# Splitting the last two modulation vectors' loads between the stage and the side slots, with their sums, gate steps and row scaling rescheduled

A Trainium2 kernel in raw Bass, reviewed for correctness before it was run.

## The reference

~~~python
import math
import jax, jax.numpy as jnp
from jax import lax
import numpy as np
D_MODEL = 1024
BATCH = 1
SEQ = 1024
DEPTH = 2
N_A_LAYERS = DEPTH // 2
N_B_LAYERS = DEPTH - N_A_LAYERS
M_HEADS = 4
M_V_DIM = D_MODEL // M_HEADS
M_QK_DIM = M_V_DIM // 2
M_CHUNK = 128
GATE_CAP = 15.0
M_IN_DIM = 2 * M_HEADS * M_QK_DIM + 2 * D_MODEL + 2 * M_HEADS
A_HEADS = 16
A_KV_HEADS = 4
A_GROUP = A_HEADS // A_KV_HEADS
A_HEAD_DIM = 64
WINDOW = 128
ROPE_DIM = A_HEAD_DIM // 4
ROPE_THETA = 500000.0
D_FF = 4 * D_MODEL
DEEPNORM_ALPHA = (2 * DEPTH) ** 0.25
DEEPNORM_BETA = (8 * DEPTH) ** -0.25
LN_EPS = 1e-5
RMS_EPS = 1e-6
N_MOD = 6
kernel_name = "yoco_mlstm_swa_sink_hybrid"
F32 = jnp.float32
def layer_norm(x, g, b):
    xf = x.astype(F32)
    mu = jnp.mean(xf, axis=-1, keepdims=True)
    var = jnp.mean(jnp.square(xf - mu), axis=-1, keepdims=True)
    y = (xf - mu) * lax.rsqrt(var + LN_EPS)
    return (y * g.astype(F32) + b.astype(F32)).astype(x.dtype)
def modulate(x, shift, scale):
    return x * (1 + scale) + shift
def rope_partial(x, pos):
    half = ROPE_DIM // 2
    inv_freq = ROPE_THETA ** (-jnp.arange(half, dtype=F32) / half)
    ang = pos.astype(F32)[..., None] * inv_freq
    cos = jnp.cos(ang)[:, :, None, :]
    sin = jnp.sin(ang)[:, :, None, :]
    xr = x[..., :ROPE_DIM].astype(F32)
    x1, x2 = xr[..., :half], xr[..., half:]
    rot = jnp.concatenate([x1 * cos - x2 * sin, x2 * cos + x1 * sin], axis=-1).astype(x.dtype)
    return jnp.concatenate([rot, x[..., ROPE_DIM:]], axis=-1)
def mlstm_mixer(u, w_in, b_gates, norm_w, w_out):
    B, S, _ = u.shape
    H, L, dk, dv = M_HEADS, M_CHUNK, M_QK_DIM, M_V_DIM
    nq = H * dk
    proj = u @ w_in
    q, k, v, o, gi, gf = jnp.split(
        proj, [nq, 2 * nq, 2 * nq + D_MODEL, 2 * nq + 2 * D_MODEL, 2 * nq + 2 * D_MODEL + H], axis=-1)
    gates = (jnp.concatenate([gi, gf], axis=-1) + b_gates).astype(F32)
    gates = GATE_CAP * jnp.tanh(gates / GATE_CAP)
    log_i = gates[..., :H]
    log_f = jax.nn.log_sigmoid(gates[..., H:])
    nc = S // L
    def to_chunks(t, d):
        return t.astype(F32).reshape(B, nc, L, H, d).transpose(1, 0, 3, 2, 4)
    def gate_chunks(t):
        return t.reshape(B, nc, L, H).transpose(1, 0, 3, 2)
    qc = to_chunks(q, dk)
    kc = to_chunks(k, dk) / math.sqrt(dk)
    vc = to_chunks(v, dv)
    lic, lfc = gate_chunks(log_i), gate_chunks(log_f)
    causal = jnp.tril(jnp.ones((L, L), dtype=bool))
    def step(carry, inp):
        C, n, m = carry
        qb, kb, vb, li, lf = inp
        bcum = jnp.cumsum(lf, axis=-1)
        dmat = bcum[..., :, None] - bcum[..., None, :] + li[..., None, :]
        dmat = jnp.where(causal, dmat, -jnp.inf)
        inter = bcum + m[..., None]
        m_t = jnp.maximum(inter, jnp.max(dmat, axis=-1))
        w_intra = jnp.exp(dmat - m_t[..., None])
        w_inter = jnp.exp(inter - m_t)
        s_qk = jnp.einsum('bhtd,bhsd->bhts', qb, kb) * w_intra
        num = (w_inter[..., None] * jnp.einsum('bhvd,bhtd->bhtv', C, qb)
               + jnp.einsum('bhts,bhsv->bhtv', s_qk, vb))
        den = w_inter * jnp.einsum('bhd,bhtd->bht', n, qb) + jnp.sum(s_qk, axis=-1)
        h = num / jnp.maximum(jnp.abs(den), jnp.exp(-m_t))[..., None]
        b_last = bcum[..., -1]
        d_end = b_last[..., None] - bcum + li
        m_new = jnp.maximum(b_last + m, jnp.max(d_end, axis=-1))
        w_state = jnp.exp(d_end - m_new[..., None])
        decay = jnp.exp(b_last + m - m_new)
        C_new = decay[..., None, None] * C + jnp.einsum('bhs,bhsv,bhsd->bhvd', w_state, vb, kb)
        n_new = decay[..., None] * n + jnp.einsum('bhs,bhsd->bhd', w_state, kb)
        return (C_new, n_new, m_new), h
    init = (jnp.zeros((B, H, dv, dk), F32), jnp.zeros((B, H, dk), F32), jnp.zeros((B, H), F32))
    _, hs = lax.scan(step, init, (qc, kc, vc, lic, lfc))
    hs = hs * lax.rsqrt(jnp.mean(jnp.square(hs), axis=-1, keepdims=True) + RMS_EPS)
    hs = hs.transpose(1, 0, 3, 2, 4).reshape(B, S, H * dv)
    hs = hs * norm_w.astype(F32) * jax.nn.sigmoid(o.astype(F32))
    return hs.astype(u.dtype) @ w_out
def swa_sink_attention(q, k, v, sinks):
    B, S = q.shape[:2]
    L = WINDOW
    nb = S // L
    qb = q.reshape(B, nb, L, A_KV_HEADS, A_GROUP, A_HEAD_DIM)
    def band(t):
        tb = t.reshape(B, nb, L, A_KV_HEADS, A_HEAD_DIM)
        prev = jnp.pad(tb[:, :-1], ((0, 0), (1, 0), (0, 0), (0, 0), (0, 0)))
        return jnp.concatenate([prev, tb], axis=2)
    kb, vb = band(k), band(v)
    scores = jnp.einsum('bnqkgd,bnskd->bnkgqs', qb, kb).astype(F32) / math.sqrt(A_HEAD_DIM)
    qi = jnp.arange(L)[:, None]
    sj = jnp.arange(2 * L)[None, :]
    in_window = (sj > qi) & (sj <= qi + L)
    blk = jnp.arange(nb)[:, None, None]
    mask = in_window[None] & ((blk > 0) | (sj[None] >= L))
    scores = jnp.where(mask[None, :, None, None], scores, -jnp.inf)
    sink = sinks.astype(F32).reshape(A_KV_HEADS, A_GROUP)[None, None, :, :, None, None]
    mx = jnp.maximum(jnp.max(scores, axis=-1, keepdims=True), sink)
    e = jnp.exp(scores - mx)
    probs = e / (jnp.sum(e, axis=-1, keepdims=True) + jnp.exp(sink - mx))
    out = jnp.einsum('bnkgqs,bnskd->bnqkgd', probs.astype(v.dtype), vb)
    return out.reshape(B, S, A_HEADS * A_HEAD_DIM)
def setup_inputs(seed: int = 0) -> dict:
    key = jax.random.key(seed)
    ks = jax.random.split(key, 24)
    nrm = jax.random.normal
    D = D_MODEL
    kv_dim = A_KV_HEADS * A_HEAD_DIM
    x = nrm(ks[0], (BATCH, SEQ, D), F32)
    c = nrm(ks[1], (BATCH, D), F32)
    offsets = jax.random.randint(ks[2], (BATCH, 1), 0, 1024, dtype=jnp.int32)
    positions = offsets + jnp.arange(SEQ, dtype=jnp.int32)[None, :]
    ada_w = nrm(ks[3], (DEPTH, D, N_MOD * D), F32) * (0.1 * D ** -0.5)
    ada_b = nrm(ks[4], (DEPTH, N_MOD * D), F32) * 0.01
    kv_ada_w = nrm(ks[5], (D, 2 * D), F32) * (0.1 * D ** -0.5)
    kv_ada_b = nrm(ks[6], (2 * D,), F32) * 0.01
    a_w_in = nrm(ks[7], (N_A_LAYERS, D, M_IN_DIM), F32) * D ** -0.5
    b_i = nrm(ks[8], (N_A_LAYERS, M_HEADS), F32) * 0.01
    b_f = jnp.linspace(3.0, 6.0, M_HEADS, dtype=F32)[None, :] + nrm(ks[9], (N_A_LAYERS, M_HEADS), F32) * 0.01
    a_b_gates = jnp.concatenate([b_i, b_f], axis=-1)
    a_norm_w = 1.0 + 0.02 * nrm(ks[10], (N_A_LAYERS, D), F32)
    a_w_out = nrm(ks[11], (N_A_LAYERS, D, D), F32) * (D ** -0.5 * DEEPNORM_BETA)
    w_k = nrm(ks[12], (D, kv_dim), F32) * D ** -0.5
    w_v = nrm(ks[13], (D, kv_dim), F32) * (D ** -0.5 * DEEPNORM_BETA)
    w_kv = jnp.concatenate([w_k, w_v], axis=-1)
    b_w_q = nrm(ks[14], (N_B_LAYERS, D, A_HEADS * A_HEAD_DIM), F32) * D ** -0.5
    b_sinks = nrm(ks[15], (N_B_LAYERS, A_HEADS), F32) * 0.5
    b_w_o = nrm(ks[16], (N_B_LAYERS, A_HEADS * A_HEAD_DIM, D), F32) * ((A_HEADS * A_HEAD_DIM) ** -0.5 * DEEPNORM_BETA)
    mlp_w_up = nrm(ks[17], (DEPTH, D, D_FF), F32) * D ** -0.5
    mlp_w_down = nrm(ks[18], (DEPTH, D_FF, D), F32) * (D_FF ** -0.5 * DEEPNORM_BETA)
    ln_g = 1.0 + 0.02 * nrm(ks[19], (2 * DEPTH, D), F32)
    ln_b = 0.02 * nrm(ks[20], (2 * DEPTH, D), F32)
    return {"x": x, "c": c, "positions": positions, "ada_w": ada_w, "ada_b": ada_b,
            "kv_ada_w": kv_ada_w, "kv_ada_b": kv_ada_b, "a_w_in": a_w_in, "a_b_gates": a_b_gates,
            "a_norm_w": a_norm_w, "a_w_out": a_w_out, "w_kv": w_kv, "b_w_q": b_w_q,
            "b_sinks": b_sinks, "b_w_o": b_w_o, "mlp_w_up": mlp_w_up, "mlp_w_down": mlp_w_down,
            "ln_g": ln_g, "ln_b": ln_b}
def reference(x, c, positions, ada_w, ada_b, kv_ada_w, kv_ada_b, a_w_in, a_b_gates, a_norm_w,
              a_w_out, w_kv, b_w_q, b_sinks, b_w_o, mlp_w_up, mlp_w_down, ln_g, ln_b):
    B, S, _ = x.shape
    kv_dim = A_KV_HEADS * A_HEAD_DIM
    cs = jax.nn.silu(c)
    h = x
    k_sh = v_sh = None
    for layer in range(DEPTH):
        if layer == N_A_LAYERS:
            kv_mod = (cs @ kv_ada_w + kv_ada_b)[:, None, :]
            kv_shift, kv_scale = jnp.split(kv_mod, 2, axis=-1)
            kv = modulate(h, kv_shift, kv_scale) @ w_kv
            k_sh = rope_partial(kv[..., :kv_dim].reshape(B, S, A_KV_HEADS, A_HEAD_DIM), positions)
            v_sh = kv[..., kv_dim:].reshape(B, S, A_KV_HEADS, A_HEAD_DIM)
        mod = (cs @ ada_w[layer] + ada_b[layer])[:, None, :]
        sh_m, sc_m, g_m, sh_f, sc_f, g_f = jnp.split(mod, N_MOD, axis=-1)
        u = modulate(h, sh_m, sc_m)
        if layer < N_A_LAYERS:
            y = mlstm_mixer(u, a_w_in[layer], a_b_gates[layer], a_norm_w[layer], a_w_out[layer])
        else:
            j = layer - N_A_LAYERS
            q = rope_partial((u @ b_w_q[j]).reshape(B, S, A_HEADS, A_HEAD_DIM), positions)
            y = swa_sink_attention(q, k_sh, v_sh, b_sinks[j]) @ b_w_o[j]
        h = layer_norm(DEEPNORM_ALPHA * h + (1 + g_m) * y, ln_g[2 * layer], ln_b[2 * layer])
        u = modulate(h, sh_f, sc_f)
        y = jnp.square(jax.nn.relu(u @ mlp_w_up[layer])) @ mlp_w_down[layer]
        h = layer_norm(DEEPNORM_ALPHA * h + (1 + g_f) * y, ln_g[2 * layer + 1], ln_b[2 * layer + 1])
    return h
_drawn_inputs = setup_inputs
def setup_inputs(seed=0):
    import zlib
    import numpy as np
    out = dict(_drawn_inputs(seed))
    spreads = {}
    factors = {'ada_b': 4.497,
     'kv_ada_w': 4.989,
     'kv_ada_b': 30.505,
     'a_norm_w': 26.567,
     'b_sinks': 38.656}
    for name, (base, spread) in spreads.items():
        noise = np.random.default_rng([zlib.crc32(name.encode()), seed]).standard_normal(out[name].shape)
        drawn = base * np.exp(spread * noise) if base else spread * noise
        out[name] = __import__('jax').numpy.asarray(drawn.astype(out[name].dtype))
    for name, factor in factors.items():
        out[name] = (out[name] * factor).astype(out[name].dtype)
    return out
~~~

## The kernel before

This version passed the check below.

Parts that the change does not touch are left out, as marked.

~~~python
import math
from contextlib import ExitStack
import numpy as np
import concourse.bass as bass
from concourse import mybir
F32 = mybir.dt.float32
F32R = mybir.dt.float32r
I32 = mybir.dt.int32
ALU = mybir.AluOpType
ACT = mybir.ActivationFunctionType
P = 128
S = 1024
D = 1024
DFF = 4 * D
T = S // P
K = D // P
HALF = 512
H = 4
DV = D // H
HC = H * T
AH = 16
UNITS = AH // 4 * T
PAIRS = UNITS // 2
HD = 64
GROUP = 4
ROT = HD // 4
RH = ROT // 2
THETA = 500000.0
CAP = 15.0
ALPHA = 4.0 ** 0.25
LN_EPS = 1e-5
RMS_EPS = 1e-6
MASKED = -3.0e38
ROUNDER = 1.5 * 2.0 ** 23
TWO_PI = (6.28125, 1.9350051879882812e-3, 3.0199159819733e-7)
PI_IN = 3.1415925
SC_M0, SH_M0, G_M0, SH_F0, SC_F0, G_F0, SH_KV, SC_KV, SH_M1, SC_M1, G_M1, SH_F1, SC_F1, G_F1 = range(14)
NVEC = 14
SUMMED = [SC_M0, SH_F0, SC_F0, SH_KV, SC_KV, SH_M1, SC_M1, G_M1, G_F1, SH_F1, SC_F1]
SUM_NUMBER = {v: n for n, v in enumerate(SUMMED)}
SUM_BANK = {v: 6 + n % 2 for n, v in enumerate(SUMMED[1:8])} | {SH_F1: 7, SC_F1: 7}
IN_GATE_ROW = (SC_F0, SC_KV, SC_M1, G_F1)
SUMMED_BEFORE = {SH_KV: SH_F0, SC_KV: SC_F0, SH_M1: SH_KV, SC_M1: SC_KV, G_M1: SH_M1, G_F1: SC_M1, G_M0: G_M1}
BESIDE_QK = {6: [(SH_F0, 0, 4)], 7: [(SH_F0, 4, 8)], 8: [(SC_F0, 0, 4)], 9: [(SC_F0, 4, 8)], 10: [(SH_KV, 0, 4)],
             11: [(SH_KV, 4, 8)], 12: [(SC_KV, 0, 4)], 13: [(SC_KV, 4, 8)]}
BESIDE_V = [[(SH_M1, 0, 3)], [(SH_M1, 3, 6)], [(SH_M1, 6, 8), (SC_M1, 0, 1)], [(SC_M1, 1, 4)], [(SC_M1, 4, 7)],
            [(SC_M1, 7, 8), (G_M1, 0, 2)], [(G_M1, 2, 5)], [(G_M1, 5, 6)], [(G_M1, 6, 8)], [(G_F1, 0, 1)],
            [(G_F1, 1, 2)], [(G_F1, 2, 4)], [(G_F1, 4, 5)], [(G_F1, 5, 7)], [(G_F1, 7, 8)], []]
BESIDE_OUT0 = {1: (G_F0, 0, 1), 2: (G_F0, 1, 2), 3: (G_F0, 2, 4), 4: (G_F0, 4, 5), 5: (G_F0, 5, 7), 6: (G_F0, 7, 8)}
BESIDE_Q = {1: (SH_F1, 0, 3), 2: (SH_F1, 3, 6), 3: (SH_F1, 6, 8), 4: (SC_F1, 0, 2), 5: (SC_F1, 2, 5), 6: (SC_F1, 5, 8)}
W_QK, W_V, W_O, W_OUT, W_MLP0 = 0, 8, 16, 24, 32
CHUNKS = DFF // HALF
W_KV = W_MLP0 + 8 * CHUNKS
W_Q = W_KV + 4
W_OP = W_Q + 8
W_MLP1 = W_OP + 8
N_W = W_MLP1 + 8 * CHUNKS
SLOTS = 6
RING = 3
def slot_of(w):
    for first in (W_MLP0, W_MLP1):
        if first <= w < first + 8 * CHUNKS:
# ... lines 63 to 83 left out
CHUNK_LOADS = [2, 3, 4, 5, 6, 7]
LOADS_AT = {2: (2,), 3: (3, 4), 4: (5,), 5: (6,), 6: (7,)}
UP = [(0, 0), (1, 0), (0, 1), (1, 1), (2, 0), (3, 0), (2, 1), (3, 1)]
SEVEN = range(1, CHUNKS - 1)
QUADRANT = {"P7": (1, 1), "P4": (1, 0), "P2": (0, 0), "P1": (0, 0), "P6": (1, 0), "P5": (1, 1), "P3": (0, 1)}
PLAIN_GROUPS = 8 + 16
UPS = ("P7", "P4", "P2", "P1", "P6", "P5", "P3")
DOWNS = ("P2", "P1", "P7", "P4", "P6", "P5", "P3")
BOTH_GROUPS = 14 + 28
UP_RAW = dict(zip(UPS, (6, 7, 23, 22, 1, 0, 20)))
UP_HI = dict(zip(UPS, (21, 15, 11, 15, 11, 15, 11)))
# ... lines 95 to 97 left out
H_LO = {"P2": 7, "P1": 22, "P7": H21, "P4": H22, "P6": H11, "P5": HS1, "P3": H12}
H_HI = {"P2": 6, "P1": 21, "P7": 20, "P4": B21, "P6": 21, "P5": B12, "P3": BT4}
D_LO = {"P2": B21, "P1": B11, "P7": B12, "P4": BT4, "P6": BT2, "P5": BT1, "P3": B22}
D_HI = {"P2": 23, "P1": 1, "P7": 0, "P4": 23, "P6": B11, "P5": H22, "P3": H11}
HI_ORDER = {x: n + 1 for n, x in enumerate((("h", "P1"), ("h", "P2"), ("d", "P2"), ("d", "P1"), ("d", "P7"), ("h", "P7"),
                                            ("h", "P4"), ("d", "P4"), ("h", "P6"), ("d", "P6"), ("h", "P5"), ("d", "P5"),
                                            ("h", "P3"), ("d", "P3")))}
LAST_H_HI = {H11: 16, H12: 17, H22: 18, H21: 19}
FINAL_ROWS = (1, 6)
LAST_D_HI = {B12: BT1, B22: BT2, B11: BT4, B21: 23}
def both_start(first, c):
    return first + PLAIN_GROUPS + BOTH_GROUPS * (c - 1)
def load_order():
    out = []
    def ada(v, first=0, end=K):
        out.extend(("ada", v, k) for k in range(first, end))
    def w(*blocks):
# ... lines 115 to 135 left out
            w(*((24, 25) if t == 4 else (26, 27)))
    w(28, 29)
    for t in range(T):
        if t == T - 1:
            w(30, 31)
        if t in BESIDE_OUT0:
            ada(*BESIDE_OUT0[t])
    w(32, 33)
    w(*[W_MLP0 + j for j in CHUNK_LOADS])
    early = len(out)
    w(*range(96, 106))
    for t in BESIDE_Q:
        ada(*BESIDE_Q[t])
    w(*range(106, 118))
    w(*[W_MLP1 + j for j in CHUNK_LOADS])
    return out, early, after_v
def in_side(vec, k):
    return vec in (SH_F0, SC_F0, SH_KV, SC_KV, SH_M1, SC_M1, G_M1) or vec == G_F1 and k % 2 == 0
SIDE = [(vec, k) for parts in (*BESIDE_QK.values(), *BESIDE_V) for vec, first, end in parts for k in range(first, end)
        if in_side(vec, k)]
SIDE_SLOT = [(0, 1, 2, 3)[n % 4] if n < 16 else (2, 3)[n % 2] if n < 24 else (4, 5, 6)[n % 3] if n < 56 else 4
             for n in range(len(SIDE))]
SIDE_SEM = [(0, 1, 2, 3, 0, 1, 2)[x] for x in SIDE_SLOT]
IN_TURN, N_EARLY, AFTER_V = load_order()
AFTER_V += AFTER_V % 2
GATED = 4 * (CHUNKS - 1)
N_STAGE = len(IN_TURN) + GATED
GATE_BASE = (N_EARLY, N_STAGE)
MLP_BLOCKS = [[("w", w) for w in range(first + 8, first + 8 * CHUNKS)] for first in (W_MLP0, W_MLP1)]
ORDER = (IN_TURN[:N_EARLY] + MLP_BLOCKS[0] + IN_TURN[N_EARLY:] + MLP_BLOCKS[1] +
         [("ada", v, k) for v, k in SIDE])
CHUNK_BASE = (N_EARLY, len(IN_TURN) + len(MLP_BLOCKS[0]))
SIDE_BASE = len(ORDER) - len(SIDE)
N_LOADS = len(ORDER)
COUNTED = IN_TURN[:N_EARLY] + [("gate", n) for n in range(GATED)] + IN_TURN[N_EARLY:]
NUMBER = {x: n for n, x in enumerate(COUNTED)}
WEIGHTS_BEFORE = [sum(x[0] == "w" for x in COUNTED[:n]) for n in range(N_STAGE + 1)]
SCALED_BEFORE = [sum(x[0] == "w" and is_scaled(x[1]) for x in COUNTED[:n]) for n in range(N_STAGE + 1)]
assert sorted(x[1] for x in ORDER if x[0] == "w") == list(range(N_W))
assert N_EARLY % 2 == 0 and N_STAGE % 2 == 0 and len(MLP_BLOCKS[0]) % 2 == 0
def issue_order():
    taken = [("w", w) for w in range(6)]
    for w in range(6, 14):
        taken += [("w", w)] + [("ada", vec, k) for vec, first, end in BESIDE_QK[w] for k in range(first, end)]
    for tile in range(2 * T):
        taken += [("w", w) for w in ((14, 15) if tile == T - 1 else ())]
        taken += [("ada", vec, k) for vec, first, end in BESIDE_V[tile] for k in range(first, end)]
        taken += [("w", w) for w in ((7 + tile,) if tile in (T + 1, T + 2) else ())]
    out = []
    for x in taken:
        if x[0] == "ada" and in_side(*x[1:]):
            n = SIDE.index(x[1:])
            later = [m for m in range(n + 1, len(SIDE)) if SIDE_SLOT[m] == SIDE_SLOT[n]]
            if later:
                out.append(("side", later[0]))
        elif NUMBER[x] + 2 < AFTER_V:
            out.append(("turn", NUMBER[x] + 2))
        if x == ("w", 4):
            out += [("side", n) for n in range(4)]
        if x == ("w", 11):
            out += [("side", 24), ("side", 25)]
        if x == ("ada", SH_KV, 6):
            out.append(("side", 26))
    return out
CHUNK_ROWS = ("b12", "b22", "b11", "b21", "a21", "a22", "a11", "a12")
N_BOTH = len(SEVEN) + 1
H_LOWS, D_LOWS, POOL_LOWS = 7 * len(SEVEN) + 4, 4 * len(SEVEN) + 4, 3 * len(SEVEN)
OPERAND_HIS, W_SUMS, H_SUMS = 14 * len(SEVEN) + 8, 4 * len(SEVEN), 4 * len(SEVEN)
MLP = ("mlp0", "mlp1")
def query_groups():
    out = []
    for n in range(2 * T):
# ... lines 208 to 211 left out
QUERY = query_groups()
# ... lines 213 to 239 left out
ENGINES, FIRST = group_engines()
QUERY_GROUP = {x: FIRST["q"] + n for n, x in enumerate(QUERY)}
ACT_BEFORE = [ENGINES[:g].count("A") for g in range(len(ENGINES) + 1)]
DVE_BEFORE = [ENGINES[:g].count("D") for g in range(len(ENGINES) + 1)]
PASSES = [W_V, W_V + 4, W_O, W_O + 4, W_OUT, W_OUT + 4, W_KV, W_Q, W_Q + 4, W_OP, W_OP + 4]
# ... lines 245 to 267 left out
LAG = 2
LATE = {1: (108,), 2: (109,), 7: (110, 111), 9: (112,), 10: (113,)}
def build(nc, stream, early, xt, x, consts, out):
    ctx = ExitStack()
    def sb(name, shape, dt=F32, where=ctx):
        return where.enter_context(nc.sbuf_tensor(name, shape, dt))
    def sem(name):
        return ctx.enter_context(nc.semaphore(name))
    with ctx:
# ... lines 277 to 351 left out
        ps = ctx.enter_context(nc.psum_tensor("ps", [P, 8, HALF], F32))
        M = RING
        X = RING + 1
        rows_dram = nc.dram_tensor("rows_dram", (2, HC, P), F32, kind="Internal").ap()
        resid_dram = nc.dram_tensor("resid_dram", (T, P, D), F32, kind="Internal").ap()
        ulo_dram = nc.dram_tensor("ulo_dram", (len(UPS), P, 4, HALF), F32, kind="Internal").ap()
# ... lines 358 to 522 left out
        SUM_PLACES = (("P7", (0, 1)), ("P4", (1, 0)), ("P6", (1, 1)), ("P5", (0, 0)))
# ... lines 524 to 549 left out
        def loaded(eng, n, i=0, per=0):
            eng.wait_ge(stage_loaded[n % 2], 16 * (n // 2 + 1) + 8 * per * i)
        block = ctx.enter_context(nc.Block())
        @block.sync
        def _(sp):
            sp.dma_start(cs[:, 0, :], consts["c"]).then_inc(c_in, 16)
            for vec in range(2):
                for k in range(K):
                    sp.dma_start(early_chunk(vec, k),
                                 early[2 * vec + k // 4][:, k % 4 * D:(k % 4 + 1) * D]).then_inc(early_in[vec][k], 16)
            for k in range(K):
                if k < 2:
                    sp.dma_start(stage[:, k, :], stream[k]).then_inc(stage_loaded[k], 16)
                sp.dma_start(resid[:, k, 0:S], xt[k]).then_inc(xt_in[k], 16)
            def load_pairs(start, end, shift):
                with sp.Fori(start // 2, end // 2) as i:
                    for b in range(2):
                        sp.wait_ge(loads_used, 2 * i + (b - 1))
                        sp.dma_start(stage[:, b, :], stream[2 * i + (b + shift)]).then_inc(stage_loaded[b], 16)
            def load_one(n):
                sp.wait_ge(loads_used, n - 1)
                sp.dma_start(stage[:, n % 2, :], stream[n]).then_inc(stage_loaded[n % 2], 16)
            def load_side(n):
                former = [x for x in range(n) if SIDE_SLOT[x] == SIDE_SLOT[n]]
                if former:
                    sp.wait_ge(side_used, former[-1] + 1)
                elif SIDE_SLOT[n] < 4:
                    sp.wait_ge(early_sum, K)
                else:
                    sp.wait_ge(gate_m, 6)
                    sp.wait_ge(gate_v, 11)
                    sp.wait_ge(side_used, max(x for x in range(n) if SIDE_SEM[x] == SIDE_SEM[n]) + 1)
                dst = side_place(SIDE_SLOT[n])
                src = stream[SIDE_BASE + n]
# ... lines 584 to 607 left out
            def store_lows(m):
                sp.wait_ge(ut_ready, 2 * ((TR_LN0, TR_LN2)[m] + T))
                for product, where in (("P1", (0, 0)), ("P2", (1, 0)), ("P3", (1, 1))):
                    sp.dma_start(ulo_dram[UPS.index(product)], fr(quarter(ulo, *where))).then_inc(lo_stored, 16)
            def store_sum(m, n):
                sp.wait_ge(u_sum_lo, 4 * m + n + 1)
# ... lines 614 to 660 left out
                first = both_start(FIRST[MLP[m]], CHUNKS - 1)
                down_row(m, "b11", len(SEVEN), 0)
                after(first, 2, 0)
                ring_load("P1")
                down_row(m, "b21", len(SEVEN), 0)
                after(first, 4, 0)
                ring_load("P6")
                after(first, 6, 0)
                ring_load("P5")
                after(first, 8, 0)
                ring_load("P3")
            mlp_loads(0)
            load_pairs(N_EARLY + GATED, N_STAGE, len(MLP_BLOCKS[0]) - GATED)
            mlp_loads(1)
            for t in range(T - 1):
                if t < T - 2:
                    sp.wait_ge(final_by_pool, t + 1)
                else:
                    sp.wait_ge(final_by_dve, 1)
                sp.dma_start(out[t * P:(t + 1) * P, :], resid[:, t, 0:D]).then_inc(stored, 16)
            for half in range(2):
                cut = slice(half * HALF, (half + 1) * HALF)
                sp.wait_ge(final_by_dve, 2 + half)
                sp.dma_start(out[(T - 1) * P:T * P, cut], resid[:, T - 1, cut]).then_inc(stored, 16)
            sp.wait_ge(stored, 16 * (T + 1))
        @block.gpsimd
        def _(pool):
# ... lines 688 to 722 left out
            def load_rows(j):
                for r, src in enumerate(("ln_g", "ln_b")):
                    pool.dma_start(lnrows[:, r, :], consts[src][j].partition_broadcast(P)).then_inc(rows_in, 16)
            def norm_scale(ln, t):
                j = t % 2
                pool.wait_ge(moments_ready, T * ln + t + 1)
                step.mark(pool.tensor_scalar(rstd[:, j, :], moments[:, j, 1:2], LN_EPS, None, ALU.add))
                step.mark(pool.tensor_tensor(rstd[:, j, :], rstd[:, j, :], neghalf[:, 0:1], ALU.pow))
# ... lines 731 to 740 left out
            def mlp_sums(m):
# ... lines 742 to 749 left out
                pool.wait_ge(group_done, first + 2)
                pool.dma_start(lnrows[:, 1, :], consts["ln_b"][2 * m].partition_broadcast(P)).then_inc(rows_in, 16)
            mlp_sums(0)
            for t in range(T):
                norm_scale(1, t)
            pool.wait_ge(group_done, FIRST["kv"])
            pool.dma_start(mask[:], consts["mask"]).then_inc(att_in, 16)
            def scale_probs(n):
# ... lines 758 to 763 left out
            for p in range(PAIRS):
                for r in range(2):
                    scale_probs(2 * p + r)
                if p == 0:
                    pool.wait_ge(sum_done, len(SUMMED))
                    for dst, src in ((lnrows[:, 1, :], "ln_g"), (acc[:], "ln_b")):
                        pool.dma_start(dst, consts[src][1].partition_broadcast(P)).then_inc(rows_in, 16)
                t = p + 1 - T
                if 0 <= t < T:
# ... lines 773 to 783 left out
            for r, src in enumerate(("ln_g", "ln_b")):
                pool.dma_start(w_whole[:, FINAL_ROWS[r], :],
                               consts[src][3].partition_broadcast(P)).then_inc(rows_in, 16)
            def add_row(t):
                pool.wait_ge(scaled_out, t + 1)
                pool.wait_ge(rows_in, 160)
                pool.tensor_tensor(resid[:, t, 0:D], resid[:, t, 0:D], w_whole[:, FINAL_ROWS[1], :],
                                   ALU.add).then_inc(final_by_pool, 1)
# ... lines 792 to 796 left out
        def _(act):
# ... lines 798 to 802 left out
            act.wait_ge(c_in, 16)
            act.activation(cs[:, 1, :], cs[:, 0, :], ACT.Exp, scale=-1.0).then_inc(gate_e, 1)
            def split(n, w, i=0, per=0):
                if is_scaled(w):
# ... lines 807 to 810 left out
                if former is not None:
                    if early_release(former):
                        act.wait_ge(released, early_release(former))
                    else:
                        act.wait_ge(group_done, groups_through(former) + 24 * i)
                act.activation(whi[:, slot_of(w), :], stage[:, n % 2, :], ACT.Copy).then_inc(hi_ready, 1)
            def splits(*blocks):
                for w in blocks:
                    split(NUMBER["w", w], w)
            splits(0)
            for k in range(K):
# ... lines 822 to 828 left out
                act.wait_ge(u_made_by_act, k + 1)
                act.activation(uhi[:, k, :], resid[:, k, 0:S], ACT.Copy).then_inc(u_hi, 1)
            splits(2, 3)
            def evac_qk(n, halves=(0, 1)):
# ... lines 833 to 1119 left out
            def high_in_place(m, n):
                where = SUM_PLACES[n][1]
                act.wait_ge(u_sum_lo, 4 * m + n + 1)
                act.activation(quarter(ulo, *where), quarter(u_whole, *where), ACT.Copy).then_inc(u_hi_whole, 1)
            def mlp_through(m):
                mlp_up(m)
# ... lines 1126 to 1154 left out
            def evac_kt(t):
                act.wait_ge(kt_done, t + 1)
                act.activation(kt[:, :, t * P:(t + 1) * P],
                               ps[:, M, 0:2 * P].rearrange("p (m n) -> p m n", m=2), ACT.Copy).then_inc(kt_evac, 1)
            for t in range(T):
                if t == 6:
# ... lines 1161 to 1175 left out
            def take_q(nh, t):
                g = QUERY_GROUP["t", nh, t]
                act.wait_ge(group_done, g + 1)
                act.activation(resid[:, t, nh * HALF:(nh + 1) * HALF], ps[:, g % RING, :], ACT.Copy,
                               scale=1.0 / math.sqrt(HD)).then_inc(act_evac, 1)
            def exps(n):
                p, r = n // 2, n % 2
# ... lines 1183 to 1198 left out
            def out_hi(p):
# ... lines 1200 to 1203 left out
                act.activation(uhi[:, 4 * m:4 * m + 4, b * P:(b + 1) * P],
                               ps[:, X + 3, :].rearrange("p (k n) -> p k n", k=4), ACT.Copy).then_inc(at_hi, 1)
            for t in range(T - 4):
                take_q(0, t)
# ... lines 1208 to 1212 left out
            for p in range(PAIRS):
# ... lines 1214 to 1217 left out
                    exps(2 * p + 2)
                if p != T:
                    take_pt(2 * p + 1)
                if p == T:
                    take_q(1, T - 2)
                    take_q(1, T - 1)
                if p + 1 < PAIRS:
                    exps(2 * p + 3)
                out_hi(p)
                if p < T:
                    take_q(*((1, p - 2) if p >= 2 else (0, T - 2 + p)))
                splits(*LATE.get(p, ()))
                if p == 4:
                    scale_rows(1, lnrows[:, 1, :], acc[:])
            splits(114, 115)
            for t in range(T):
                make_xhat(2, t)
                if t == 1:
                    scale_rows(2, lnrows[:])
                if t == 3:
                    make_gate_row(FIRST["gf1"])
                if t == 4:
                    splits(116, 117)
                if t >= LAG:
                    make_u(TR_LN2, t - LAG, mulv[:, 4, :], addv[:, 4, :])
            for t in range(T - LAG, T):
                make_u(TR_LN2, t, mulv[:, 4, :], addv[:, 4, :])
            mlp_through(1)
            def rows_to_psum():
                act.wait_ge(rows_in, 160)
                act.wait_ge(dve_evac, DVE_BEFORE[both_start(FIRST["mlp1"], end)] + 6)
                for r in range(2):
                    act.activation(ps[:, X + 2 * r:X + 2 * r + 2, :], place(FINAL_ROWS[r]),
                                   ACT.Copy).then_inc(final_rows, 1)
            rows_to_psum()
            for t in range(T - 1):
# ... lines 1254 to 1260 left out
        def _(v):
# ... lines 1262 to 1268 left out
            step.mark(v.tensor_tensor(cs[:, 0, :], cs[:, 0, :], cs[:, 1, :], ALU.mult))
            def ada(vec, k):
                total = total_of(vec)
                if k == 0:
# ... lines 1273 to 1286 left out
                else:
                    if in_side(vec, k - 1):
                        v.wait_ge(side_used, SIDE.index((vec, k - 1)) + 1)
                    else:
                        v.wait_ge(loads_used, NUMBER["ada", vec, k - 1] + 1)
                    ins = v.scalar_tensor_tensor(total, src, cs[:, 0, k:k + 1], total, ALU.mult, ALU.add)
                ins.then_inc(used, 1)
            def adas(vec, first, end):
                for k in range(first, end):
                    ada(vec, k)
            def take_mod(vec):
                v.wait_ge(sum_done, SUM_NUMBER[vec] + 1)
                dst = mods[:, vec, :]
                v.tensor_tensor(dst, ps[:, SUM_BANK.get(vec, M), 0:K], dst, ALU.add).then_inc(sum_read, 1)
            def scale(n, w, i=0, per=0):
                if is_scaled(w):
                    loaded(v, n, i, per)
# ... lines 1304 to 1314 left out
            def preps(*blocks):
                for w in blocks:
                    scale(NUMBER["w", w], w)
                    low(NUMBER["w", w], w)
            def parts(w):
                for part in BESIDE_QK[w]:
                    adas(*part)
            def modulation(j, sc, sh, ln=None, inv=1.0):
                v.wait_ge(sum_read, max(SUM_NUMBER.get(x, 0) for x in (sc, sh)) + 1)
                step.mark(v.tensor_scalar(mulv[:, j, :], mods[:, sc, :], 1.0, inv, ALU.add, ALU.mult))
# ... lines 1325 to 1418 left out
            v.wait_ge(gate_m, 4)
            step.mark(v.tensor_copy(gt[0:1, 3, :], ps[0:1, M, 0:2 * HC]))
            step.mark(v.tensor_tensor(sums, ends, sums, ALU.add))
            for h in range(H):
                part = slice(h * T, (h + 1) * T)
                step.mark(v.tensor_tensor_scan(m_row[:, part], ends[:, part], sums[:, part], 0.0,
                                               ALU.add, ALU.max))
            step.mark(v.memset(m_prev, 0.0))
            v.tensor_copy(m_prev.rearrange("p (h t) -> p h t", t=T)[:, :, 1:T],
                          m_row.rearrange("p (h t) -> p h t", t=T)[:, :, 0:T - 1]).then_inc(gate_v, 1)
            parts(8)
            preps(9)
            v.wait_ge(gate_m, 5)
            step.mark(v.tensor_copy(m_prev_col, ps[0:HC, M, 0:1]))
            step.mark(v.tensor_scalar(row[:, 4, :], row[:, 4, :], m_prev_col, None, ALU.max))
            v.tensor_scalar(negm[:], row[:, 4, :], -1.0, None, ALU.mult).then_inc(gate_v, 1)
            v.tensor_tensor(row[:, 7, :], row[:, 2, :], row[:, 4, :], ALU.add).then_inc(gate_v, 1)
            parts(9)
            preps(10)
            v.wait_ge(gate_m, 6)
            v.tensor_copy(cols[:], ps[:, M, 0:5 * HC].rearrange("p (a n) -> p a n", a=5)).then_inc(gate_v, 1)
            v.memset(resid[:].rearrange("p t (h n) -> p t h n", h=H)[:, :, :, DV:DV + 1], 1.0)
            parts(10)
            take_mod(SH_F0)
            preps(11)
            parts(11)
            preps(12)
            parts(12)
            take_mod(SC_F0)
            preps(13)
            parts(13)
            def evac_v(nh, t):
                g = FIRST["v"] + T * nh + t
                v.wait_ge(group_done, g + 1)
                dst = resid[:, t, :].rearrange("p (h n) -> p h n", h=H)[:, 2 * nh:2 * nh + 2, 0:DV]
# ... lines 1454 to 1541 left out
            def add_bias(vec):
                v.wait_ge(loads_used, NUMBER["ada", vec, K - 1] + 1)
                for k in range(K):
                    part = acc[:, k * P:(k + 1) * P]
# ... lines 1546 to 1560 left out
            def make_lo(event, t):
                for j in range(2):
                    v.wait_ge(ut_hi, 2 * (event + t) + j + 1)
                    cut = slice(t * P, (t + 1) * P)
                    v.tensor_tensor(ulo[:, 4 * j:4 * j + 4, cut], u_whole[:, 4 * j:4 * j + 4, cut],
                                    fr(uhi[:, 4 * j:4 * j + 4, cut]), ALU.subtract).then_inc(ut_ready, 1)
            def angles():
                v.wait_ge(att_in, 48)
                pos = rope[:, 0, 0:T]
# ... lines 1570 to 1597 left out
            make_lo(TR_HS, T - 1)
            def half_stats(ln, t, half):
                if t >= LAG:
                    v.wait_ge(xhat_ready, T * ln + t - 1)
                return v.bn_stats(stats[:, t % 2, 6 * half:6 * half + 6],
                                  resid[:, t, half * HALF:(half + 1) * HALF])
            def norm(ln, t, halves=(0, 1)):
                for half in halves:
                    step.mark(half_stats(ln, t, half))
# ... lines 1607 to 1609 left out
                dst = resid[:, t, nh * HALF:(nh + 1) * HALF]
                v.scalar_tensor_tensor(dst, dst, alpha, ps[:, g % RING, :], ALU.mult,
                                       ALU.add).then_inc(dve_evac, 1)
            v.wait_ge(resid_in, 16 * T)
            for t in range(T):
                if t == T - 1:
                    preps(30, 31)
                add_out(FIRST["out0"] + t, t, 0, ALPHA)
                if t in BESIDE_OUT0:
                    adas(*BESIDE_OUT0[t])
                if t == 0:
                    modulation(1, SC_F0, SH_F0, ln=0)
            add_bias(G_F0)
            for t in range(T):
                g = half_group("out1", t)
                add_out(g, t, 1, ALPHA)
                v.wait_ge(dve_evac, DVE_BEFORE[g] + 1)
                norm(0, t)
                if t == 4:
                    gate_row_made("gf0")
                    preps(32, 33)
                if t >= LAG:
                    take_u(TR_LN0, t - LAG, mulv[:, 1, :], addv[:, 1, :])
                if t > LAG:
                    make_lo(TR_LN0, t - LAG - 1)
# ... lines 1635 to 1638 left out
            def mlp_chunk(m):
                first, w0 = FIRST[MLP[m]], (W_MLP0, W_MLP1)[m]
                rest = {0: (0,), 1: (1,), 2: (2,), 4: (3,), 5: (4,), 6: (5,), 7: (6, 7)}
                for u in range(8):
# ... lines 1643 to 1647 left out
                    v.tensor_tensor(q, q, q, ALU.mult).then_inc(relu_sq, 1)
                    if loads and not is_scaled(loads[0]):
                        low(NUMBER["w", loads[0]], loads[0])
                        loads.pop(0)
                    for w in loads:
                        scale(NUMBER["w", w], w)
                    v.wait_ge(h_hi, 8 * m + u + 1)
                    v.tensor_tensor(hlo[:, f, cut], q, fr(hhi[:, f, cut]), ALU.subtract).then_inc(h_ready, 1)
                    for w in loads:
                        low(NUMBER["w", w], w)
                    for t in rest.get(u, ()):
                        scaled_turned(m, t)
                    if m == 0 and u == 3:
                        angles()
                        modulation(2, SC_KV, SH_KV, ln=1)
                        modulation(3, SC_M1, SH_M1, ln=1)
                for d in range(16):
                    t, nh = d // 2, d % 2
                    g = first + 8 + d
                    v.wait_ge(h_written, 3 * T * m + t + 1)
                    v.wait_ge(group_done, g + 1)
                    v.wait_ge(dve_evac, max(DVE_BEFORE[g] - 15, DVE_BEFORE[first + 8]))
                    dst = resid[:, t, nh * HALF:(nh + 1) * HALF]
                    v.tensor_tensor(dst, ps[:, g % RING, :], dst, ALU.add).then_inc(dve_evac, 1)
                    beside_first(m, d)
            def first_up_sum(m, q, i):
                v.wait_ge(up_in[0], 16 * (N_BOTH * m + q + 1) + 16 * i)
                v.wait_ge(up_in[1], 16 * (N_BOTH * m + q + 1) + 16 * i)
# ... lines 1676 to 1686 left out
            def both_up_low(m, product, q, i):
                n = UP_RAW[product]
                v.wait_ge(up_hi, 7 * (N_BOTH * m + q) + UPS.index(product) + 1 + 7 * i)
                v.tensor_tensor(place_r(n), place(n), fr(place_r(UP_HI[product])), ALU.subtract).then_inc(up_lo, 1)
            def add_shift(m, t):
                v.wait_ge(dve_evac, DVE_BEFORE[both_start(FIRST[MLP[m]], CHUNKS - 1)])
                v.wait_ge(rows_ready, (2, 5)[m])
                v.tensor_tensor(resid[:, t, 0:D], resid[:, t, 0:D], lnrows[:, 1, :], ALU.add).then_inc(h_written, 1)
            def both_chunk(m, first, q, i, last=False):
                def gate(j):
# ... lines 1697 to 2014 left out
            def affine_kv(t):
                v.wait_ge(resid_in, 16 * (T + t + 1))
                v.wait_ge(rows_ready, 3)
                step.mark(v.tensor_tensor(resid[:, t, 0:D], resid[:, t, 0:D], lnrows[:, 1, :], ALU.mult))
                v.tensor_tensor(resid[:, t, 0:D], resid[:, t, 0:D], acc[:], ALU.add).then_inc(h_written, 1)
            def add_first(t):
                v.wait_ge(h_written, 2 * T + t + 1)
# ... lines 2022 to 2029 left out
                if t in BESIDE_Q:
                    adas(*BESIDE_Q[t])
                if t == T - 2:
                    totals(0)
                    totals(1)
                    take_mod(SH_F1)
                    preps(106, 107)
            for p in range(PAIRS):
                more = p + 1 < PAIRS
                if more:
                    maxima(p + 1, 0)
                    maxima(p + 1, 1)
                if p == 0:
                    take_mod(SC_F1)
                if 1 <= p <= T:
                    rotate_q(1, p - 1)
                if p >= T + 2:
                    add_first(p - T - 2)
                for w in LATE.get(p - 1, ()):
                    low(NUMBER["w", w], w)
                for w in LATE.get(p, ()):
                    scale(NUMBER["w", w], w)
                if p >= T:
                    affine_kv(p - T)
                if more:
# ... lines 2055 to 2098 left out
            tile = resid[:, T - 2, 0:D].rearrange("p (a n) -> p a n", a=2)
            v.tensor_tensor(tile, tile, shift, ALU.add).then_inc(final_by_dve, 1)
            for half in range(2):
                part = resid[:, T - 1, half * HALF:(half + 1) * HALF]
                v.wait_ge(xhat_ready, 4 * T + half)
                step.mark(v.tensor_tensor(part, part, gain[:, half, :], ALU.mult))
                v.tensor_tensor(part, part, shift[:, half, :], ALU.add).then_inc(final_by_dve, 1)
        @block.tensor
        def _(pe):
# ... lines 2108 to 2111 left out
            def need(w):
                pe.wait_ge(loads_used, NUMBER["w", w] + 1)
            def sum_vector(vec):
                total, bank = total_of(vec), SUM_BANK.get(vec, M)
                if vec == SC_M0:
                    pe.wait_ge(early_sum, K)
                elif in_side(vec, K - 1):
                    pe.wait_ge(side_used, SIDE.index((vec, K - 1)) + 1)
                else:
                    pe.wait_ge(loads_used, NUMBER["ada", vec, K - 1] + 1)
                if vec != SC_M0:
                    pe.wait_ge(sum_read, SUM_NUMBER[vec] - (1 if vec in SUM_BANK and vec != SC_F1 else 0))
                for k in range(K):
                    last = pe.matmul(ps[:, bank, k:k + 1], total[:, k * P:(k + 1) * P], ones[:, 0:1], start=True,
# ... lines 2126 to 2136 left out
            def build_row(g, n):
                pe.wait_ge(diag_ready, n)
                for half in range(2):
                    wait_evac(pe, g + half)
                    pe.matmul(ps[:, (g + half) % RING, :], ones[:, 0:1].to_broadcast([P, P]),
                              acc[:, half * HALF:(half + 1) * HALF], start=True, stop=True).then_inc(group_done, 1)
            def by_token(g, w0, t, part=(0, 1, 2, 3)):
                for j in part:
# ... lines 2145 to 2382 left out
            def both_chunk(m, first, q, i, last=False):
# ... lines 2384 to 2405 left out
                for n, name in enumerate(DOWNS):
# ... lines 2407 to 2413 left out
                    for t in range(4):
                        if former:
                            pe.wait_ge(dve_evac, d0 + 6 + 4 * DOWNS.index(former) + t + 1 + 34 * i)
                        else:
                            pe.wait_ge(act_evac, a0 + (6 if name == "P2" else 7 + min(t, 1)) + 8 * i)
# ... lines 2419 to 2453 left out
            def k_transposed(t):
# ... lines 2455 to 2457 left out
                else:
                    pe.wait_ge(sum_read, SUM_NUMBER[G_F1] + 1)
                for m in range(2):
                    last = pe.transpose(ps[:, M, m * P:(m + 1) * P], probs[:, t % 3, 0, m * P:(m + 1) * P], ident[:])
                last.then_inc(kt_done, 1)
            for t in range(T):
# ... lines 2464 to 2471 left out
                if t == 5:
# ... lines 2473 to 2475 left out
                    for half in range(2):
                        pe.matmul(ps[:, X + 1 + half, :], ones[:, 0:1].to_broadcast([P, P]),
                                  acc[:, half * HALF:(half + 1) * HALF], start=True, stop=True).then_inc(second_row, 1)
                if t >= 2:
                    k_transposed(t - 2)
# ... lines 2481 to 2534 left out
                    query(1, p, part)
                elif part[0] < 2:
                    by_token(FIRST["op0"] + p - T, W_OP, p - T, part)
                elif p > T:
                    pe.wait_ge(at_ready, p)
                    by_token(FIRST["op0"] + p - T - 1, W_OP, p - T - 1, part)
            for t in range(T):
                query(0, t)
                if t < 2:
                    k_transposed(T - 2 + t)
                else:
                    turn_q(0, t - 2)
                if t == 4:
                    sum_vector(SH_F1)
                if t == T - 1:
                    sum_vector(SC_F1)
                if t == T - 4:
                    pe.wait_ge(kt_evac, T)
                    make_scores(0, 0)
                if t == T - 3:
                    make_scores(0, 1)
            for p in range(PAIRS):
                if p + 1 < PAIRS:
                    make_scores(p + 1, 0)
                beside(p, (0,))
                turn_p(2 * p)
                if p + 1 < PAIRS:
                    make_scores(p + 1, 1)
                beside(p, (1,))
                make_pv(2 * p)
                turn_p(2 * p + 1)
                beside(p, (2, 3))
                if p == T:
                    turn_q(1, T - 2)
                make_pv(2 * p + 1)
                if p < T:
                    turn_q(*((1, p - 2) if p >= 2 else (0, T - 2 + p)))
                if p == T:
                    turn_q(1, T - 1)
            by_token(half_group("op1", 0), W_OP + 4, 0, (0, 1))
            pe.wait_ge(at_ready, PAIRS)
            by_token(FIRST["op0"] + T - 1, W_OP, T - 1, (2, 3))
# ... lines 2577 to 2581 left out
def arrange(inputs):
# ... lines 2583 to 2611 left out
    return {
# ... lines 2613 to 2616 left out
        "pair_sum": np.tile(np.eye(8, dtype=np.float32), (2, 1)),
# ... lines 2618 to 2630 left out
def kernel(**inputs):
# ... lines 2632 to 2635 left out
    aps = {k[3:]: nc.dram_tensor(k, a.shape, mybir.dt.from_np(a.dtype), kind="ExternalInput").ap()
           for k, a in arrays.items()}
    out = nc.dram_tensor("out", (S, D), F32, kind="ExternalOutput").ap()
# ... lines 2639 to 2642 left out
~~~

## The change

The loads for `SH_F1` and `SC_F1` are divided: even blocks keep going through the two-deep stage, while odd blocks use side slots 4 and 5, so the query phase waits less for weight loads. Their accumulation starts one tile earlier, the sum of `SC_F1` moves into the attention pair loop, and its reading moves one pair later in that loop. `angles()`, two `modulation` calls, the gate steps beside the QK blocks and the ALPHA scaling of the second norm's rows are also moved to places where their engines have slack.

~~~diff
--- before.py
+++ after.py
@@ -46,9 +46,9 @@
 BESIDE_V = [[(SH_M1, 0, 3)], [(SH_M1, 3, 6)], [(SH_M1, 6, 8), (SC_M1, 0, 1)], [(SC_M1, 1, 4)], [(SC_M1, 4, 7)],
             [(SC_M1, 7, 8), (G_M1, 0, 2)], [(G_M1, 2, 5)], [(G_M1, 5, 6)], [(G_M1, 6, 8)], [(G_F1, 0, 1)],
             [(G_F1, 1, 2)], [(G_F1, 2, 4)], [(G_F1, 4, 5)], [(G_F1, 5, 7)], [(G_F1, 7, 8)], []]
 BESIDE_OUT0 = {1: (G_F0, 0, 1), 2: (G_F0, 1, 2), 3: (G_F0, 2, 4), 4: (G_F0, 4, 5), 5: (G_F0, 5, 7), 6: (G_F0, 7, 8)}
-BESIDE_Q = {1: (SH_F1, 0, 3), 2: (SH_F1, 3, 6), 3: (SH_F1, 6, 8), 4: (SC_F1, 0, 2), 5: (SC_F1, 2, 5), 6: (SC_F1, 5, 8)}
+BESIDE_Q = {0: (SH_F1, 0, 2), 1: (SH_F1, 2, 5), 2: (SH_F1, 5, 8), 3: (SC_F1, 0, 3), 4: (SC_F1, 3, 5), 5: (SC_F1, 5, 8)}
 W_QK, W_V, W_O, W_OUT, W_MLP0 = 0, 8, 16, 24, 32
 CHUNKS = DFF // HALF
 W_KV = W_MLP0 + 8 * CHUNKS
 W_Q = W_KV + 4
@@ -144,18 +144,24 @@
     w(*[W_MLP0 + j for j in CHUNK_LOADS])
     early = len(out)
     w(*range(96, 106))
     for t in BESIDE_Q:
-        ada(*BESIDE_Q[t])
+        vec, first, end = BESIDE_Q[t]
+        for k in range(first, end):
+            if not in_side(vec, k):
+                ada(vec, k, k + 1)
     w(*range(106, 118))
     w(*[W_MLP1 + j for j in CHUNK_LOADS])
     return out, early, after_v
 def in_side(vec, k):
-    return vec in (SH_F0, SC_F0, SH_KV, SC_KV, SH_M1, SC_M1, G_M1) or vec == G_F1 and k % 2 == 0
+    return vec in (SH_F0, SC_F0, SH_KV, SC_KV, SH_M1, SC_M1, G_M1) or (
+        vec == G_F1 and k % 2 == 0 or vec in (SH_F1, SC_F1) and k % 2 == 1)
 SIDE = [(vec, k) for parts in (*BESIDE_QK.values(), *BESIDE_V) for vec, first, end in parts for k in range(first, end)
         if in_side(vec, k)]
-SIDE_SLOT = [(0, 1, 2, 3)[n % 4] if n < 16 else (2, 3)[n % 2] if n < 24 else (4, 5, 6)[n % 3] if n < 56 else 4
-             for n in range(len(SIDE))]
+N_SIDE_EARLY = len(SIDE)
+SIDE += [(vec, k) for vec, first, end in BESIDE_Q.values() for k in range(first, end) if in_side(vec, k)]
+SIDE_SLOT = [(0, 1, 2, 3)[n % 4] if n < 16 else (2, 3)[n % 2] if n < 24 else (4, 5, 6)[n % 3] if n < 56 else
+             4 if n < N_SIDE_EARLY else 4 + n % 2 for n in range(len(SIDE))]
 SIDE_SEM = [(0, 1, 2, 3, 0, 1, 2)[x] for x in SIDE_SLOT]
 IN_TURN, N_EARLY, AFTER_V = load_order()
 AFTER_V += AFTER_V % 2
 GATED = 4 * (CHUNKS - 1)
@@ -184,16 +190,16 @@
     out = []
     for x in taken:
         if x[0] == "ada" and in_side(*x[1:]):
             n = SIDE.index(x[1:])
-            later = [m for m in range(n + 1, len(SIDE)) if SIDE_SLOT[m] == SIDE_SLOT[n]]
+            later = [m for m in range(n + 1, N_SIDE_EARLY) if SIDE_SLOT[m] == SIDE_SLOT[n]]
             if later:
                 out.append(("side", later[0]))
         elif NUMBER[x] + 2 < AFTER_V:
             out.append(("turn", NUMBER[x] + 2))
         if x == ("w", 4):
             out += [("side", n) for n in range(4)]
-        if x == ("w", 11):
+        if x == ("ada", SH_KV, 5):
             out += [("side", 24), ("side", 25)]
         if x == ("ada", SH_KV, 6):
             out.append(("side", 26))
     return out
@@ -565,11 +571,11 @@
                 with sp.Fori(start // 2, end // 2) as i:
                     for b in range(2):
                         sp.wait_ge(loads_used, 2 * i + (b - 1))
                         sp.dma_start(stage[:, b, :], stream[2 * i + (b + shift)]).then_inc(stage_loaded[b], 16)
-            def load_one(n):
+            def load_one(n, shift=0):
                 sp.wait_ge(loads_used, n - 1)
-                sp.dma_start(stage[:, n % 2, :], stream[n]).then_inc(stage_loaded[n % 2], 16)
+                sp.dma_start(stage[:, n % 2, :], stream[n + shift]).then_inc(stage_loaded[n % 2], 16)
             def load_side(n):
                 former = [x for x in range(n) if SIDE_SLOT[x] == SIDE_SLOT[n]]
                 if former:
                     sp.wait_ge(side_used, former[-1] + 1)
@@ -669,9 +675,18 @@
                 ring_load("P5")
                 after(first, 8, 0)
                 ring_load("P3")
             mlp_loads(0)
-            load_pairs(N_EARLY + GATED, N_STAGE, len(MLP_BLOCKS[0]) - GATED)
+            shift = len(MLP_BLOCKS[0]) - GATED
+            load_pairs(N_EARLY + GATED, NUMBER["ada", SH_F1, 0], shift)
+            sp.wait_ge(group_done, FIRST["kv"])
+            for vec, first, end in BESIDE_Q.values():
+                for k in range(first, end):
+                    if in_side(vec, k):
+                        load_side(SIDE.index((vec, k)))
+                    else:
+                        load_one(NUMBER["ada", vec, k], shift)
+            load_pairs(NUMBER["w", 106], N_STAGE, shift)
             mlp_loads(1)
             for t in range(T - 1):
                 if t < T - 2:
                     sp.wait_ge(final_by_pool, t + 1)
@@ -1226,10 +1241,13 @@
                 out_hi(p)
                 if p < T:
                     take_q(*((1, p - 2) if p >= 2 else (0, T - 2 + p)))
                 splits(*LATE.get(p, ()))
-                if p == 4:
-                    scale_rows(1, lnrows[:, 1, :], acc[:])
+                if p == 3:
+                    act.wait_ge(rows_in, 80)
+                    act.activation(lnrows[:, 1, :], lnrows[:, 1, :], ACT.Copy, scale=ALPHA)
+                if p == 5:
+                    scale_rows(1, acc[:])
             splits(114, 115)
             for t in range(T):
                 make_xhat(2, t)
                 if t == 1:
@@ -1427,19 +1445,19 @@
             v.tensor_copy(m_prev.rearrange("p (h t) -> p h t", t=T)[:, :, 1:T],
                           m_row.rearrange("p (h t) -> p h t", t=T)[:, :, 0:T - 1]).then_inc(gate_v, 1)
             parts(8)
             preps(9)
+            parts(9)
             v.wait_ge(gate_m, 5)
             step.mark(v.tensor_copy(m_prev_col, ps[0:HC, M, 0:1]))
             step.mark(v.tensor_scalar(row[:, 4, :], row[:, 4, :], m_prev_col, None, ALU.max))
             v.tensor_scalar(negm[:], row[:, 4, :], -1.0, None, ALU.mult).then_inc(gate_v, 1)
             v.tensor_tensor(row[:, 7, :], row[:, 2, :], row[:, 4, :], ALU.add).then_inc(gate_v, 1)
-            parts(9)
             preps(10)
+            parts(10)
             v.wait_ge(gate_m, 6)
             v.tensor_copy(cols[:], ps[:, M, 0:5 * HC].rearrange("p (a n) -> p a n", a=5)).then_inc(gate_v, 1)
             v.memset(resid[:].rearrange("p t (h n) -> p t h n", h=H)[:, :, :, DV:DV + 1], 1.0)
-            parts(10)
             take_mod(SH_F0)
             preps(11)
             parts(11)
             preps(12)
@@ -1618,8 +1636,12 @@
                 if t in BESIDE_OUT0:
                     adas(*BESIDE_OUT0[t])
                 if t == 0:
                     modulation(1, SC_F0, SH_F0, ln=0)
+                    modulation(2, SC_KV, SH_KV, ln=1)
+                    modulation(3, SC_M1, SH_M1, ln=1)
+                if t == 2:
+                    angles()
             add_bias(G_F0)
             for t in range(T):
                 g = half_group("out1", t)
                 add_out(g, t, 1, ALPHA)
@@ -1656,12 +1678,8 @@
                     for w in loads:
                         low(NUMBER["w", w], w)
                     for t in rest.get(u, ()):
                         scaled_turned(m, t)
-                    if m == 0 and u == 3:
-                        angles()
-                        modulation(2, SC_KV, SH_KV, ln=1)
-                        modulation(3, SC_M1, SH_M1, ln=1)
                 for d in range(16):
                     t, nh = d // 2, d % 2
                     g = first + 8 + d
                     v.wait_ge(h_written, 3 * T * m + t + 1)
@@ -2038,9 +2056,9 @@
                 more = p + 1 < PAIRS
                 if more:
                     maxima(p + 1, 0)
                     maxima(p + 1, 1)
-                if p == 0:
+                if p == 1:
                     take_mod(SC_F1)
                 if 1 <= p <= T:
                     rotate_q(1, p - 1)
                 if p >= T + 2:
@@ -2543,12 +2561,10 @@
                 if t < 2:
                     k_transposed(T - 2 + t)
                 else:
                     turn_q(0, t - 2)
-                if t == 4:
+                if t == T - 3:
                     sum_vector(SH_F1)
-                if t == T - 1:
-                    sum_vector(SC_F1)
                 if t == T - 4:
                     pe.wait_ge(kt_evac, T)
                     make_scores(0, 0)
                 if t == T - 3:
@@ -2560,8 +2576,10 @@
                 turn_p(2 * p)
                 if p + 1 < PAIRS:
                     make_scores(p + 1, 1)
                 beside(p, (1,))
+                if p == 0:
+                    sum_vector(SC_F1)
                 make_pv(2 * p)
                 turn_p(2 * p + 1)
                 beside(p, (2, 3))
                 if p == T:
~~~

## The check

The check is the build for the chip, then a run in the instruction-level simulator with its race detector on. The run must end, and the outputs must be finite and agree with the reference within bounds. The ways it can end:

A. it passes
B. a data race: two accesses to the same memory (SBUF, PSUM or DRAM) that nothing orders, a PSUM bank conflict among them
C. a semaphore race: a wait that different increments can meet, or an increment or clear that is not ordered with a wait and can change what the wait sees
D. deadlock or hang: instructions wait on each other for ever, whether the build finds the cycle, the simulator stops, or the run times out
E. NaN or inf turns up in an output or on the way
F. wrong values: finite, but they differ from the reference by more than the check allows
G. a read of memory that was never written or still holds another tile's data, or an access out of bounds
H. the build refuses the kernel: no space, an operand or instruction that the hardware rules do not allow, or a check of the builder such as low-precision accumulation
I. the chip stops the program with an error

## The review, before the run

**PSUM bank 7 in the first attention pair (least trusted).**
- `SUM_BANK` keeps `SC_F1: 7`. With `RING = 3` and `X = RING + 1`, `ps[:, X + 3, :]` is also bank 7. `out_hi(p)` reads all four 128-column blocks of it for every pair, and in the PE pair loop only `make_pv` can fill it.
- So `take_mod(SC_F1)`, which reads `ps[:, 7, 0:8]`, must finish before `make_pv(0)` writes.
- Old order: PE summed `SC_F1` at `t == T - 1`. DVE took it at `p == 0`, after `maxima(1, 0)` and `maxima(1, 1)`. PE makes both of those scores before `make_pv(0)`, so `make_pv(0)` could be held for `sum_read` to reach 11.
- New PE order at p=0: scores(1,0), turn_p(0), scores(1,1), `sum_vector(SC_F1)`, `make_pv(0)`, turn_p(1), `make_pv(1)`. Scores(2,0) comes only at p=1.
- New DVE order at p=1: `maxima(2, 0)`, `maxima(2, 1)`, then `take_mod(SC_F1)`.
- The read therefore needs scores(2,0) and scores(2,1), which sit behind `make_pv(0)` on PE.
- If `make_pv(0)` waits for the read, the cycle is closed: PE waits for `sum_read` 11, and DVE waits for scores PE has not issued. `make_pv` is not shown, but `k_transposed` guards bank M with `pe.wait_ge(sum_read, SUM_NUMBER[G_F1] + 1)`. The same idiom is likely here, and the diff leaves it untouched.
- If the old order came only from DVE program order, nothing holds `make_pv(0)`. It then overwrites the eight sums, and the last MLP's scale is garbage or the accesses race. No ordering that protects the sums is possible.

**Stage numbering: safe.**
- From `n0 = N_EARLY + GATED`, blocks 96..105 are 10 loads, even blocks of the two vectors are 8, and 106..117 plus six chunk loads are 18. All `load_pairs` bounds are even.
- The stream index is `n - 28 + 56`, which equals `n + shift`. `load_one(n, shift)` and the pair loops agree.

**Side slots: counts safe, placement unseen.**
- `N_SIDE_EARLY` is 7·8 + 4 = 60. The new loads are 60..67, alternating slots 4 and 5 on semaphores 0 and 1.
- Load 60 waits for `side_used` 60, load 61 for 56, load 62 for 61 and load 63 for 62. Each wait names a block DVE uses earlier, so SP cannot block itself.
- Each slot has one load in flight on its semaphore.
- `sp.wait_ge(group_done, FIRST["kv"])` frees the place after the first MLP, as it does for `mask`. What `side_place` overlaps later is not shown.

**Accumulation waits: safe.**
- `in_side(vec, 7)` is true for both vectors, so `sum_vector` waits for `side_used` 64 or 68. The chained DVE waits cover the even blocks.
- `SH_F1` is summed at t=5 and taken at `t == T - 2`, before `SC_F1` waits for `sum_read` 10.

**QK phase: plausible.**
- `parts(9)` and `parts(10)` keep their order relative to the preps. Side 24 now follows side 23, which already needs `SH_KV` 5 used, and DVE does that after the `cols` copy. SP's `gate_v` 11 wait is then met.
- The residual risk is `SH_KV` 0 waiting for the `SH_F0` sum before the `cols` copy, should PE need `gate_v` 11 first.

**Rows: safe.**
- `rows_in` 80 is 32 + 16 + 32, so both new rows have landed.
- `scale_rows(1, acc[:])` appears to keep one `rows_ready` increment per call, matching waits 2, 3 and 5. The scaling of `lnrows[:, 1, :]` precedes it on ACT.
- Pool's wait for `sum_done` 11 is met by PE before `make_pv(0)`.

**Earlier `angles()`.** It needs `att_in` 48 by out0 tile 2. The Pool code that issues those loads is not shown, so a small hang or aliasing risk remains.

**Shapes, dtypes and numerics** are unchanged. The additions keep the order of k.

Chances: A 12%, B 12%, C 2%, D 54%, E 1%, F 15%, G 2%, H 1%, I 1%.

Forecast: D.

## The result

The version deadlocked.

~~~text
DeadlockException: Deadlock detected!
simulate(): machine quiescent with 28 timeline(s) still parked — deadlock:
  core 0 I-11520: parked on DeviceAcquire { device: Engine { engine: PE, component: WAIT_STAGE }, role: OTHER, parts: DeviceParts { mask: 65535, mode: 0 } }
  core 0 I-11520: parked on SemWait { wait: SyncWait { sync_type: semaphore, id: 150, ant_name: Some("sum_read"), wait_mode: sem_ge_imm, wait_value: Some(11), wait_reg: None }, receive_overhead_ns: 29 }
  core 0 I-11521: parked on DeviceAcquire { device: Engine { engine: PE, component: WAIT_STAGE }, role: OTHER, parts: DeviceParts { mask: 65535, mode: 0 } }
  core 0 I-11523: parked on DeviceAcquire { device: Engine { engine: PE, component: WAIT_STAGE }, role: OTHER, parts: DeviceParts { mask: 65535, mode: 0 } }
  core 0 I-14340: parked on SemWait { wait: SyncWait { sync_type: semaphore, id: 130, ant_name: Some("loads_used"), wait_mode: sem_ge_reg, wait_value: None, wait_reg: Some("SP_tmp_495") }, receive_overhead_ns: 0 }
  core 0 I-2447: parked on SemWait { wait: SyncWait { sync_type: semaphore, id: 218, ant_name: Some("p_t"), wait_mode: sem_ge_imm, wait_value: Some(2), wait_reg: None }, receive_overhead_ns: 4 }
  core 0 I-5701: parked on SemWait { wait: SyncWait { sync_type: semaphore, id: 223, ant_name: Some("exp_ready"), wait_mode: sem_ge_imm, wait_value: Some(4), wait_reg: None }, receive_overhead_ns: 7 }
  core 0 I-5703: parked on DeviceAcquire { device: Engine { engine: DVE, component: WAIT_STAGE }, role: OTHER, parts: DeviceParts { mask: 65535, mode: 0 } }
  core 0 I-5705: parked on DeviceAcquire { device: Engine { engine: DVE, component: WAIT_STAGE }, role: OTHER, parts: DeviceParts { mask: 65535, mode: 0 } }
  core 0 I-5707: parked on DeviceAcquire { device: Engine { engine: DVE, component: WAIT_STAGE }, role: OTHER, parts: DeviceParts { mask: 65535, mode: 0 } }
  core 0 I-916: parked on SemWait { wait: SyncWait { sync_type: semaphore, id: 224, ant_name: Some("den_ready"), wait_mode: sem_ge_imm, wait_value: Some(4), wait_reg: None }, receive_overhead_ns: 35 }
  core 0 I-918: parked on DeviceAcquire { device: Engine { engine: Pool, component: WAIT_STAGE }, role: OTHER, parts: DeviceParts { mask: 65535, mode: 0 } }
  core 0 I-920: parked on DeviceAcquire { device: Engine { engine: Pool, component: WAIT_STAGE }, role: OTHER, parts: DeviceParts { mask: 65535, mode: 0 } }
  core 0 I-922: parked on DeviceAcquire { device: Engine { engine: Pool, component: WAIT_STAGE }, role: OTHER, parts: DeviceParts { mask: 65535, mode: 0 } }
[cut]
~~~

## The repair

A later version passed the same check. Against the failing version:

~~~diff
--- before.py
+++ after.py
@@ -2051,19 +2051,19 @@
                     totals(0)
                     totals(1)
                     take_mod(SH_F1)
                     preps(106, 107)
             for p in range(PAIRS):
                 more = p + 1 < PAIRS
                 if more:
                     maxima(p + 1, 0)
                     maxima(p + 1, 1)
-                if p == 1:
+                if p == 0:
                     take_mod(SC_F1)
                 if 1 <= p <= T:
                     rotate_q(1, p - 1)
                 if p >= T + 2:
                     add_first(p - T - 2)
                 for w in LATE.get(p - 1, ()):
                     low(NUMBER["w", w], w)
                 for w in LATE.get(p, ()):
                     scale(NUMBER["w", w], w)
~~~

## Why

**The fault.** The change moves DVE's read of the `SC_F1` sums from `if p == 0:` to `if p == 1:` in front of `take_mod(SC_F1)`. It also moves PE's `sum_vector(SC_F1)` to just before `make_pv(2 * p)` at p=0. A wait on PE that the change does not touch still needs that read during pair 0.

**Which wait.** `SUMMED` has eleven entries, and `SC_F1` is number 10. `take_mod` adds one to `sum_read`, so the value 11 is reached only by `take_mod(SC_F1)`. The wait inside `sum_vector(SC_F1)` asks for 10, so the parked PE instruction is another one, in a line left out above.

**Where PE stands.** PE order at p=0, after `make_scores(p + 1, 0)` and `beside(p, (0,))`, is `turn_p(2 * p)`, `make_scores(p + 1, 1)`, `beside(p, (1,))`, `sum_vector(SC_F1)`, `make_pv(2 * p)`, `turn_p(2 * p + 1)`.

- Pool is parked on `den_ready` 4. If `scale_probs(n)` waits for n + 1, that is n = 3, in pair 1. Pool has then passed `pool.wait_ge(sum_done, len(SUMMED))` at p=0, so `sum_vector(SC_F1)` is done.
- ACT is parked on `p_t` 2. If each `turn_p` adds one, PE has not finished `turn_p(1)`.
- On those counts the wait for 11 lies in `make_pv(0)` or inside `turn_p(1)`.

**The cycle.** Each engine works in its program order.

1. PE holds at `sum_read` 11, and `turn_p(1)` stands there or behind it.
2. On ACT at p=0, `take_pt(2 * p + 1)` stands before `exps(2 * p + 3)`. ACT waits for PE's `turn_p(1)`, so `exps(3)` is not issued.
3. DVE is parked on `exp_ready` 4, which fits `exps(3)` as the fourth. That would be after `maxima(1, 0)` and `maxima(1, 1)`, in the part of pair 0 that is left out. `take_mod(SC_F1)` stands later, at p=1, so DVE waits for ACT.
4. PE waits for that `take_mod`, which closes the ring.

Pool's `den_ready` 4 fits a follower of DVE's totals. The `DeviceAcquire` lines other than that of I-11520, which is itself the PE instruction parked on `sum_read`, fit instructions queued behind the parked ones. SP's `loads_used` wait comes from a register-counted load loop; nothing shown places it in the ring.

Before the change, DVE took the vector at p=0 after `maxima(1, 0)` and `maxima(1, 1)`. PE makes both those scores ahead of `make_pv(0)`, so 11 could be reached.

**The repair.** One line changes: `if p == 1:` returns to `if p == 0:`. From pair 0 of PE, DVE then needs scores(1,0) and scores(1,1), and the sum itself, all of which PE issues before the stretch with the wait. The read no longer depends on `exps(3)`. This cures the cycle: the waits stay, and the order now satisfies them.

The repair keeps PE's later `sum_vector(SC_F1)`, the split loads, the side slots, the `angles()` and `modulation` moves, the gate steps and the row scaling. That version passed, so none of these caused the deadlock without the DVE move. PE's move alone is harmless; whether the DVE move would deadlock with PE's sum at its old place was not run. The visible order suggests that it would, since the wait for 11 would remain.

**Not settled.** The printed lines do not show which PE function holds the wait, nor which DVE line waits for `exp_ready` 4. The counts bound both places but do not quote them.

## On a chip

A chip would hang too, since the engines would wait on semaphores that none of them can raise any more; this was not run. It rests on the order in the code and on the Trainium skill's "Debugging Trainium Hangs", which gives an unsatisfiable set of semaphore waits as a cause of kernel hangs and describes how they end in a timeout.

## The review in hindsight

The forecast was right, and so was the stretch of code: an untouched PE wait in pair 0 for the read of `SC_F1`. The deciding step was comparing the two orders around pair 0: "The read therefore needs scores(2,0) and scores(2,1), which sit behind `make_pv(0)` on PE." With the guess that an untouched wait guards the sums, this gave the value 11 that PE is parked on.

The ring it drew is not the one that stopped the machine. DVE was parked on `exp_ready` 4, by the counts still in pair 0 and so before `maxima(2, 0)`. The part of that path in printed code is ACT's `take_pt(2 * p + 1)` standing before `exps(2 * p + 3)`, which ties `exps(3)` to `turn_p(1)`. The review did not trace ACT through the pair. The DVE line that closes it is left out above. By the printed order, moving the read past pair 0 would close either ring.

One statement went further than the lines support: "in the PE pair loop only `make_pv` can fill it". The PE bodies of `turn_p`, `turn_q` and `make_scores` are not printed, and the run leaves `turn_p(1)` open as the place of the wait.

## What to carry to other kernels

When a read that releases a buffer moves one trip later in a pipelined loop, find every wait for that release and check that the read stands behind nothing that needs the waiter. Count the semaphore value to find which call alone can reach it, then list what stands in front of that call on its own engine. Trace the third and fourth engines as well, because the ring may close through them sooner than through the two engines that were edited. Moving producer and consumer later together can still deadlock if a wait for the consumer stays where it was.
